# A change to a kernel

A Trainium2 kernel in raw Bass. Each change is traced through the code before it is run; then its result is given, and at the end why.

## The inputs

From the reference program:

~~~python
D_MODEL = 1024
BATCH = 1
SEQ = 2048
DEPTH = 1
DEC_BATCH = 8
DEC_SEQ = 16
PAST_LEN = 2048
CHUNK = 64
HEAD_DIM = 64
A_HEADS = 6
A_KV_HEADS = 2
A_GROUP = A_HEADS // A_KV_HEADS
WINDOW = 128
W_CHUNKS = WINDOW // CHUNK
B_HEADS = 6
B_CONV = 4
C_HEADS = 4
SB_BLOCK = 128
A_Q = A_HEADS * HEAD_DIM
A_KV = A_KV_HEADS * HEAD_DIM
B_W = B_HEADS * HEAD_DIM
C_W = C_HEADS * HEAD_DIM
MIX_W = A_Q + B_W + C_W
B_CONV_CH = 3 * B_W
IN_SIZES = (A_Q, A_KV, A_KV, B_CONV_CH, B_W, B_HEADS, B_HEADS, C_W, C_W, C_W)
IN_W = sum(IN_SIZES)
IN_SPLITS = tuple(sum(IN_SIZES[:i + 1]) for i in range(len(IN_SIZES) - 1))
D_FF = 2816
FFN_CONV = 3
N_MOD = 6
ALPHA = (2 * DEPTH) ** 0.25
BETA_INIT = (8 * DEPTH) ** -0.25
LN_EPS = 1e-5
RMS_EPS = 1e-6
NEG = -1e30
F32 = jnp.float32
kernel_name = "hybrid_streaming_encoder_step"
~~~

The reference program's inputs, by name, type and shape:

~~~text
x_prompt: float32 [1, 2048, 1024]
x_sample: float32 [8, 16, 1024]
c_prompt: float32 [1, 1024]
c_sample: float32 [8, 1024]
cache_a_k: float32 [1, 8, 128, 2, 64]
cache_a_v: float32 [1, 8, 128, 2, 64]
state_b_conv: float32 [1, 8, 3, 1152]
state_b_ssm: float32 [1, 8, 6, 64, 64]
cache_c_k: float32 [1, 8, 2048, 4, 64]
cache_c_v: float32 [1, 8, 2048, 4, 64]
state_ffn_conv: float32 [1, 8, 2, 2816]
ln_in_g: float32 [1024]
ln_in_b: float32 [1024]
w_ada: float32 [1, 1024, 6144]
b_ada: float32 [1, 6144]
w_in: float32 [1, 1024, 2956]
a_sinks: float32 [1, 6]
b_conv_w: float32 [1, 4, 1152]
b_a_log: float32 [1, 6]
b_dt_bias: float32 [1, 6]
b_norm_w: float32 [1, 64]
w_out: float32 [1, 1024, 1024]
ln1_g: float32 [1, 1024]
ln1_b: float32 [1, 1024]
w_gate: float32 [1, 1024, 2816]
w_up: float32 [1, 1024, 2816]
ffn_conv_w: float32 [1, 3, 2816]
w_down: float32 [1, 2816, 1024]
ln2_g: float32 [1, 1024]
ln2_b: float32 [1, 1024]
~~~

## The kernel

This version passes the check below. Parts that the changes do not touch are left out, as marked.

~~~python
from contextlib import ExitStack
import numpy as np
import concourse.bass as bass
from concourse import mybir
F32 = mybir.dt.float32
F32R = mybir.dt.float32r
BF16 = mybir.dt.bfloat16
ALU = mybir.AluOpType
ACT = mybir.ActivationFunctionType
AX = mybir.AxisListType
P = 128
D = 1024
DC = D // P
SEQ = 2048
DEC_B, DEC_T = 8, 16
TOKENS = SEQ + DEC_B * DEC_T
PAST = 2048
HD = 64
A_HEADS, A_KV, A_GROUP = 6, 2, 3
WINDOW = 128
B_HEADS, B_CONV = 6, 4
C_HEADS = 4
B_W = B_HEADS * HD
CONV_CH = 3 * B_W
IN_W = 2956
D_FF = 2816
FC = D_FF // P
FFN_CONV = 3
N_COND = 1 + DEC_B
# ... lines 30 to 32 left out
NEG = -1e30
LOG_EXP_TABLES = "natural_log_exp_and_others"
SIGMOID_TABLES = "sigmoid_and_others"
GROUP = 512
GT = GROUP // P
GROUPS = SEQ // GROUP
# ... lines 39 to 41 left out
ZBA_W = B_W + 2 * B_HEADS
CONV_CHUNKS = CONV_CH // P
QKT_AQ, QKT_AK, QKT_CQ, QKT_CK, QKT_N = 0, 3, 4, 6, 8
def signals(nc, ctx, stage, names):
    handles = {n: nc.alloc_semaphore(f"{stage}_{n}") for n in names.split()}
    ctx.callback(nc.clear_and_free_semaphores, list(handles.values()))
    return handles
def signal(nc, ctx, stage, name):
    return signals(nc, ctx, stage, name)[name]
def row_broadcast(row, n=P):
    return row.to_broadcast([n, row.shape[1]])
def build_constants(nc, K):
    with ExitStack() as ctx:
        ctx.callback(nc.all_engine_barrier)
        s = signals(nc, ctx, "constants", "filled")
        block = ctx.enter_context(nc.Block())
        @block.gpsimd
        def _(pool):
            pool.memset(K["ident"][:], 0.0)
            pool.memset(K["ones"][:], 1.0)
            pool.memset(K["sel"][:], 1.0).then_inc(s["filled"], 1)
            pool.wait_ge(s["filled"], 1)
            pool.affine_select(out=K["ident"][:], in_=K["ident"][:], compare_op=ALU.not_equal, fill=1.0,
                               base=0, pattern=[[-1, P]], channel_multiplier=1)
            pool.affine_select(out=K["sel"][:, 0, :], in_=K["sel"][:, 0, :], compare_op=ALU.is_equal,
                               fill=0.0, base=0, pattern=[[0, P]], channel_multiplier=1)
            pool.affine_select(out=K["sel"][:, 1, :], in_=K["sel"][:, 1, :], compare_op=ALU.is_equal,
                               fill=0.0, base=-1, pattern=[[-1, DEC_B], [0, DEC_T]],
                               channel_multiplier=1)
def layer_norm_stats(dve, x, stats, mean_var, tiles):
# ... lines 72 to 75 left out
    for t in range(tiles):
        last = dve.bn_aggr(mean_var[:, t, :], stats[:, t].rearrange("p a b -> p (a b)"))
    return last
def rstd_of(pool, rstd, variance, eps, minus_half):
# ... lines 80 to 86 stand in the diff
    LAST = FGROUPS - 1
    HIST = B_CONV - 1
    HR = DEC_B * HIST
    NL = HIST + HR
    TAIL = DEC_B * (HIST + DEC_T)
    QKS = (QKT_CK, QKT_CK + 1, QKT_AK, QKT_CQ, QKT_CQ + 1, 0, 1, 2)
    FEATS = CONV_CHUNKS + len(QKS)
    UNITS = FEATS + DC
    FIRST_W = C_HEADS * HD + P
    TOK_W = FIRST_W + ZBA_W
# ... lines 97 to 109 left out
    with ExitStack() as ctx:
        ctx.callback(nc.all_engine_barrier)
        sb = lambda name, shape: ctx.enter_context(nc.sbuf_tensor(name, shape, F32))
        ps = lambda name, shape: ctx.enter_context(nc.psum_tensor(name, shape, F32))
# ... lines 114 to 162 stand in the diff
        def _(sp):
            w_in = IN["w_in"][0]
            by_k = w_in.rearrange("(k p) n -> p k n", p=P)
            w_ada = IN["w_ada"][0].rearrange("(k p) n -> p k n", p=P)
            def load_ada_rows(a):
# ... lines 168 to 179 stand in the diff
                    sp.wait_ge(s["low_ready"], u - RAW + 1)
                if i >= FEATS:
                    k = i - FEATS
                    at = 0
                    for c0, width in ((CK0 + C_HEADS * HD, C_HEADS * HD), (AV0, P), (BZ0, ZBA_W)):
# ... lines 185 to 189 left out
                if i % 2 == 0:
                    c0 = BQKV0 + i // 2 * P
                elif QKS[i // 2] < QKT_AK:
                    for v in range(A_KV):
                        c0 = AQ0 + (v * A_GROUP + QKS[i // 2]) * HD
                        sp.dma_start(dst[:, :, v * HD:(v + 1) * HD], by_k[:, :, c0:c0 + HD]).then_inc(w_loaded[r], 16)
                    return
                else:
                    c0 = {QKT_AK: AK0, QKT_CQ: CQ0, QKT_CQ + 1: CQ0 + P, QKT_CK: CK0, QKT_CK + 1: CK0 + P}[QKS[i // 2]]
                sp.dma_start(dst, by_k[:, :, c0:c0 + P]).then_inc(w_loaded[r], 16)
            def store_feature(g, i):
                at = slice(g * FG, g * FG + tiles_of(g) * P)
# ... lines 202 to 209 left out
                if q >= QKT_CK:
                    sp.dma_start(S["qkT"][q, :, at], ck[:, q - QKT_CK, 0:width]).then_inc(ck_stored[q - QKT_CK], 16)
                else:
                    n = g * (len(QKS) - 2) + i // 2 - 2
                    sp.dma_start(S["qkT"][q, :, at], qk[:, n % 3, 0:width]).then_inc(qk_stored[n % 3], 16)
            def store_rows(g):
                tiles = tiles_of(g)
                at = slice(g * FG, g * FG + tiles * P)
                by_tile = lambda dst: dst.rearrange("(t p) d -> p t d", p=P)
                out = {(who, a): OUT[f"{who}_c_{a}"].rearrange("l b t h d -> (l b t) (h d)") for who in "ps" for a in "kv"}
                sp.wait_ge(s["ck_copied"], 2 * (g + 1))
                sp.wait_ge(s["tok_first"], g * FT + tiles)
# ... lines 222 to 235 stand in the diff
            for a in range(2 * DC):
                load_ada_rows(a)
                if a >= 2 * DC - RAW:
# ... lines 239 to 243 left out
            for g in range(FGROUPS):
                for i in range(UNITS):
                    u = g * UNITS + i
                    if g < 4 and i < DC:
                        load_ada((2 + g) * DC + i)
                    if u + RAW < N_UNITS:
# ... lines 250 to 269 stand in the diff
                if g < LAST:
                    pool.dma_start(x[:], IN["x_prompt"][0, g * FG:(g + 1) * FG, :].rearrange("(t p) d -> p t d", p=P)
                                   ).then_inc(s["x_loaded"], 16)
                else:
                    pool.dma_start(x[:, 0], IN["x_prompt"][0, g * FG:SEQ, :]).then_inc(s["x_loaded"], 16)
                    pool.dma_start(x[:, 1], IN["x_sample"].rearrange("b t d -> (b t) d")).then_inc(s["x_loaded"], 16)
            pool.dma_start(rows_in[0:B_CONV, 0:CONV_CH], IN["b_conv_w"][0]).then_inc(s["rows_loaded"], 16)
# ... lines 277 to 279 left out
            pool.dma_start(ln_g[:], row_broadcast(IN["ln_in_g"])).then_inc(s["lnrow_loaded"], 16)
            pool.dma_start(ln_b[:], row_broadcast(IN["ln_in_b"])).then_inc(s["lnrow_loaded"], 16)
# ... lines 282 to 284 left out
            for g in range(FGROUPS):
# ... lines 286 to 289 left out
                pool.wait_ge(s["x0_ready"], g * FT + tiles)
                pool.dma_start(S["x0"][g * FG:g * FG + tiles * P, :].rearrange("(t p) d -> p t d", p=P),
                               x[:, 0:tiles]).then_inc(s["x0_stored"], 16)
                if g < LAST:
                    pool.wait_ge(s["x0_stored"], 16 * (g + 1))
                    pool.wait_ge(s["turned"], (g + 1) * FT)
                    load_x(g + 1)
            pool.wait_ge(s["x0_stored"], 16 * FGROUPS)
        @block.tensor
        def _(pe):
# ... lines 300 to 312 stand in the diff
                                     columns[:, q * 512:(q + 1) * 512], start=(k == 0), stop=(k == DC - 1))
                last.then_inc(s["ada_used"], 1)
            def turn_mod():
                pe.wait_ge(s["mod_rows_ready"], 1)
                for i in range(4):
                    last = pe.transpose(ps_B[:, 4, i * P:(i + 1) * P], mod_rows[:, i * P:(i + 1) * P], K["ident"][:])
                last.then_inc(s["mod_turned"], 1)
            def ada_rows(a, bank):
# ... lines 321 to 327 stand in the diff
                pe.wait_ge(s["gate_added"], 2 * n + half + 1)
                for who in range(2):
                    last = pe.matmul(ps_B[:, banks[who], :], K["sel"][:, who, :], gate_rows[:, n, half * 512:half * 512 + 512],
                                     start=True, stop=True)
                last.then_inc(s["gate_ps"], 1)
            def turn(g, t):
                pe.wait_ge(s["x0_ready"], g * FT + t + 1)
# ... lines 335 to 366 left out
            for g in range(FGROUPS):
# ... lines 368 to 370 left out
                for i in range(UNITS):
# ... lines 372 to 388 left out
                    else:
# ... lines 390 to 397 left out
                        for t in range(tiles):
                            for j, (c0, c1) in enumerate(((0, FIRST_W), (FIRST_W, TOK_W))):
                                out = ps_B[:, 2 * t + j, 0:c1 - c0]
                                at = slice(t * P, (t + 1) * P)
# ... lines 402 to 441 left out
        def _(act):
# ... lines 443 to 447 left out
            def modulate(g, t):
# ... lines 449 to 451 left out
                else:
# ... lines 453 to 455 left out
                    for k in range(DC):
                        last = act.activation(h[:, n % 2, k, :], ps_B[:, turn_bank(t) + k // 4, k % 4 * P:(k % 4 + 1) * P],
                                              ACT.Identity, bias=K["modT"][:, 0, k, 0:1], scale=K["modT"][:, 1, k, 0:1])
                    last.then_inc(s["modulated"], 1)
                    act.drain()
                act.activation(hT_high[:, g % 2, :, t * P:(t + 1) * P], h[:, n % 2], ACT.Identity
# ... lines 462 to 468 stand in the diff
                    act.activation(tok[:, t, FIRST_W + B_W:TOK_W], ps_B[:, 2 * t + 1, B_W:ZBA_W], ACT.Identity
                                   ).then_inc(s["tok_second"], 1)
            act.wait_ge(s["cond_loaded"], 32)
            act.activation(cond_silu, cond, ACT.Silu).then_inc(s["silu_done"], 1)
# ... lines 473 to 477 left out
            for g in range(FGROUPS):
                tokens = tiles_of(g) * P
                own = tokens if g < LAST else tokens - P
# ... lines 481 to 519 left out
        def _(dve):
# ... lines 521 to 575 left out
            def add_gate(n, half):
# ... lines 577 to 579 left out
                at = slice(half * 512, half * 512 + 512)
# ... lines 581 to 587 left out
            def convolve(dst, src, f):
# ... lines 589 to 591 left out
                    else:
                        dve.drain()
                        last = dve.scalar_tensor_tensor(dst, src(j), taps[:, f, j:j + 1], dst, ALU.mult, ALU.add)
# ... lines 595 to 608 stand in the diff
            def conv_chunk(g, f):
                m = g * CONV_CHUNKS + f
                tokens = tiles_of(g) * P
                own = tokens if g < LAST else tokens - P
# ... lines 613 to 622 left out
                convolve(conv[:, b, 0:own], lambda j: raw[:, b, j:j + own], f).then_inc(s["conv_done"], 1)
# ... lines 624 to 639 left out
            for kind in (1, 4):
                at = slice(kind * DC, (kind + 1) * DC)
# ... lines 642 to 695 left out
            dve.sem_inc(s["last_kept"], 1)
# ... lines 697 to 700 left out
            dve.tensor_copy(rows_out[0:NL, 1024:CONV_CH], ps_B[0:NL, 2, 0:CONV_CH - 1024]).then_inc(s["last_ready"], 1)
# ... lines 702 to 707 left out
UP_PIECES = ((0, 364), (728, 364), (1456, 360))
UP_N = max(n for _, n in UP_PIECES)
UP_QUARTER = DC // 2 * P
UP_ROWS = FFN_CONV + DEC_B * (FFN_CONV - 1)
def early_up(nc, ctx, carried, first_group, early):
# ... lines 713 to 715 left out
    up = {"x_raw": chunk[:, 0:used].rearrange("p (k t) -> p k t", k=DC), "chunk_tail": chunk[:, used:], "mixT": mixT,
# ... lines 717 to 719 left out
          "raw": carried.enter_context(nc.sbuf_tensor("gate_raw", [P, 2 * (FFN_CONV - 1 + 2 * UP_N)], F32))}
# ... lines 721 to 728 left out
    half = DC // 2
# ... lines 730 to 740 left out
    half = DC // 2
# ... lines 742 to 745 left out
    n, half = UP_PIECES[piece][1], DC // 2
# ... lines 747 to 750 left out
    n, half = UP_PIECES[piece][1], DC // 2
# ... lines 752 to 758 left out
def stage_mix_out(nc, K, early, opening, w_sums, IN, S):
    TILES = TOKENS // P
    w_chunk, mixT, w_loaded, mix_loaded = (early[n] for n in ("w_chunk", "mixT", "w_loaded", "mix_loaded"))
    with ExitStack() as ctx:
        ctx.callback(nc.all_engine_barrier)
        sb = lambda name, shape: ctx.enter_context(nc.sbuf_tensor(name, shape, F32))
        ps = lambda name, shape: ctx.enter_context(nc.psum_tensor(name, shape, F32))
# ... lines 766 to 772 left out
        stats = sb("ln1_stats", [P, 1, 2, 6])
        mean_var = sb("ln1_mean_var", [P, 1, 2])
        rstd = sb("ln1_rstd", [P, 1])
        minus_half, eps = sb("ln1_minus_half", [P, 1]), sb("ln1_eps", [P, 1])
# ... lines 777 to 959 left out
        last = dve.tensor_tensor(split(hT, k), split(hT, k), by_sequence(kind, k), ALU.add)
    return last
def stage_ffn_up(nc, K, IN, S, opening, last_raw):
    HIST = FFN_CONV - 1
    HR = DEC_B * HIST
    PIECES, NMAX = UP_PIECES, UP_N
    PAIRS = FC // 2
    PER = 2 * PAIRS
# ... lines 968 to 974 left out
    with ExitStack() as ctx:
        ctx.callback(nc.all_engine_barrier)
        sb = lambda name, shape: ctx.enter_context(nc.sbuf_tensor(name, shape, F32))
        sb_r = lambda name, shape: ctx.enter_context(nc.sbuf_tensor(name, shape, F32R))
        ps = ctx.enter_context(nc.psum_tensor("ps_products", [P, 5, 512], F32))
# ... lines 980 to 992 left out
        conv = by_half(spare[:, 0:4 * NMAX])
# ... lines 994 to 1360 left out
def stage_ffn_down(nc, K, IN, OUT, S, opening, last_raw):
    HIST = FFN_CONV - 1
    NL = HIST + DEC_B * HIST
    TILES_OF = (4, 4, 4, 3, 2)
    FGROUPS, FT = len(TILES_OF), max(TILES_OF)
    RING, SPLIT = DOWN_RING, 4
    FG, STEPS = FT * P, 2 * FC
    BEFORE = [sum(TILES_OF[:it]) for it in range(FGROUPS + 1)]
    assert BEFORE[-1] * P == TOKENS
    with ExitStack() as ctx:
        ctx.callback(nc.all_engine_barrier)
        sb = lambda name, shape: ctx.enter_context(nc.sbuf_tensor(name, shape, F32))
        sb_r = lambda name, shape: ctx.enter_context(nc.sbuf_tensor(name, shape, F32R))
        ring, loaded = opening["down_ring"], opening["down_loaded"]
# ... lines 1375 to 1381 left out
        stats, mean_var = sb("ln2_stats", [P, FT, 2, 6]), sb("ln2_mean_var", [P, FT, 2])
        rstd = sb("ln2_rstd", [P, FT])
        minus_half, eps = sb("ln2_minus_half", [P, FT]), sb("ln2_eps", [P, FT])
# ... lines 1385 to 1439 left out
        def _(pe):
# ... lines 1441 to 1445 left out
            for n in range(FGROUPS * STEPS):
# ... lines 1447 to 1457 left out
                for t in range(tiles):
                    tok = slice(t * P, (t + 1) * P)
# ... lines 1460 to 1466 left out
        def _(act):
# ... lines 1468 to 1476 left out
            for n in range(FGROUPS * STEPS):
                round_step(n)
                if n in (1, 6):
                    part = int(n == 6)
                    c0, c1 = (0, 16 * P) if part == 0 else (16 * P, D_FF)
# ... lines 1482 to 1563 left out
def copy_first_part(pool, n, w_sums, IN, S):
    total, first, _ = weight_sum(n, IN, S)
    pool.dma_start(total, first).then_inc(w_sums[f"copied{n}"], 16)
ADDS = 8
def add_second_part(pool, n, part, w_sums, IN, S):
    total, _, second = weight_sum(n, IN, S)
# ... lines 1570 to 1576 stand in the diff
    SC = HD ** -0.5
    CACHE_AT, ROWS_AT = 3, 5
    with ExitStack() as ctx:
        ctx.callback(nc.all_engine_barrier)
        sb = lambda name, shape: ctx.enter_context(nc.sbuf_tensor(name, shape, F32))
        ps = lambda name, shape: ctx.enter_context(nc.psum_tensor(name, shape, F32))
        qT, kT = sb("aqT", [P, G, TOKENS]), sb("akT", [P, TOKENS])
        v_rows, v_late = sb("av_rows", [P, TILES, P]), sb("av_rows_late", [P, TILES + 1, P])
        p = sb("probs", [P, 2, A_KV, G, KEYS + 1])
# ... lines 1586 to 1592 stand in the diff
        s_kT, s_qT = sb("s_kT", [P, DEC_B, SKEYS]), sb("s_qT", [P, DEC_B, C])
        s_sink = sb("s_sink", [P, 1])
        s_p = sb("s_probs", [P, DEC_B, SKEYS + 1])
        s_top, s_neg_top, s_den = (sb(n, [P, DEC_B]) for n in ("s_top", "s_neg_top", "s_den"))
        s_pT, s_restT = sb("s_probsT", [P, DEC_B, P]), sb("s_probs_restT", [DEC_T, DEC_B, P])
        ak_rows = sb("ak_rows", [P, 2, P])
        ps_S = ps("ps_scores", [P, A_KV, 4, 256])
        ps_T = ps("ps_probsT", [P, A_KV, 512])
        ps_R = ps("ps_probs_restT", [P, 512])
        ps_O = ps("ps_window_out", [P, 512])
        s = signals(nc, ctx, "window", "sink_loaded sink_placed blank_ready scores_done bias_ready exps_done p_ready "
                             "turned turned_copied_dve turned_copied_act out_done mix_copied s_loaded cache_loaded "
# ... lines 1605 to 1628 stand in the diff
            sp.dma_start(qT[:, :, new], S["qkT"][QKT_AQ:QKT_AK, :, new].rearrange("g p t -> p g t")).then_inc(s["s_loaded"], 16)
            sp.dma_start(s_new_v[:], S["av"][new, :].rearrange("(b t) d -> t b d", b=DEC_B)).then_inc(s["s_loaded"], 16)
            rows = lambda a: a.rearrange("l b w h d -> (l b) w (h d)")
            keep = WINDOW - DEC_T
            sp.dma_start(rows(OUT["p_a_v"])[0], S["av"][SEQ - WINDOW:SEQ, :]).then_inc(s["moved"], 16)
# ... lines 1634 to 1638 left out
            def store(i):
                at = slice(i * PIECE, (i + 1) * PIECE)
                sp.wait_ge(s["mix_copied"], (i + 1) * PER)
                sp.dma_start(S["mixT"][0:G, :, at].rearrange("g p t -> p g t"), mix[:, :, at]).then_inc(s["mix_stored"], 16)
            store(0)
            sp.wait_ge(s["rows_ready"], 1)
            sp.dma_start(rows(OUT["p_a_k"])[0], ak_rows[:, 0]).then_inc(s["moved"], 16)
            for b in range(DEC_B):
                sp.dma_start(rows(OUT["s_a_k"])[b, keep:, :], ak_rows[b * DEC_T:(b + 1) * DEC_T, 1]).then_inc(s["moved"], 16)
            for i in range(1, PIECES):
                store(i)
            sp.wait_ge(s["s_mix_copied"], 1)
            sp.dma_start(S["mixT"][0:G, :, new].rearrange("g p t -> p g t"), mix[:, :, new]).then_inc(s["mix_stored"], 16)
            sp.wait_ge(s["moved"], 16 * (5 + DEC_B))
# ... lines 1653 to 1662 stand in the diff
            for h in range(A_HEADS):
                v, g = h // G, h % G
                r = slice(v * C + g * DEC_T, v * C + (g + 1) * DEC_T)
                pool.dma_start(s_sink[r], IN["a_sinks"][0:1, h:h + 1].to_broadcast([DEC_T, 1])).then_inc(s["sink_loaded"], 16)
            build_delta_masks(pool, M)
            for n in range(4):
                copy_first_part(pool, n, w_sums, IN, S)
        @block.tensor
# ... lines 1671 to 1677 stand in the diff
                    pe.wait_ge(s["exps_done"], 2 * t)
                for g in range(G):
                    for c in range(2):
                        q0, k0 = t * P + c * C, (t - 1) * P + c * C
# ... lines 1682 to 1689 stand in the diff
                pe.wait_ge(s["p_ready"], t * 2 + v + 1)
                if t and v == 0:
                    pe.wait_ge(s["turned_copied_dve"], t)
                    pe.wait_ge(s["turned_copied_act"], t)
                for g in range(G):
# ... lines 1695 to 1699 left out
            def weigh(t):
# ... lines 1701 to 1703 left out
                if t == 0:
                    pe.wait_ge(s["blank_ready"], 1)
                if t:
                    pe.wait_ge(s["mix_copied"], t)
                out = ps_O[:, 0:G * P].rearrange("d (g q) -> d g q", g=G)
                for c in range(2):
                    q = slice(c * C, (c + 1) * C)
# ... lines 1711 to 1724 stand in the diff
                pe.wait_ge(s["cache_loaded"], 32)
                pe.wait_ge(s["turned_copied_dve"], CACHE_AT + 1)
# ... lines 1727 to 1732 left out
            def turn_rows():
                pe.wait_ge(s["s_loaded"], 48)
                pe.wait_ge(loaded[PIECES - 1], 64)
# ... lines 1736 to 1788 left out
        def _(act):
# ... lines 1790 to 1831 left out
            for half in range(2):
                act.wait_ge(s["s_turned"], half + 1)
                act.activation(s_restT[:, half * 4:half * 4 + 4].rearrange("k b q -> k (b q)"),
                               ps_S[0:DEC_T, half].rearrange("k a n -> k (a n)")[:, 0:4 * P], ACT.Identity
# ... lines 1836 to 1842 stand in the diff
                last = dve.memset(ps_S[C:P, v, 0:G, 0:C], NEG)
            last.then_inc(s["sink_placed"], 1)
            def largest(t):
                b = t % 2
                dve.wait_ge(s["scores_done"], t + 1)
                for v in range(A_KV):
                    dve.tensor_reduce(top[:, b, v], ps_S[:, v, 0:G, 0:KEYS + 1], AX.X, ALU.max)
                    dve.drain()
                    dve.tensor_scalar(neg_top[:, b, v], top[:, b, v], -SC, None, ALU.mult).then_inc(s["bias_ready"], 1)
            def normalise(t, v):
                b = t % 2
                dve.wait_ge(s["exps_done"], t * 2 + v + 1)
                dve.reciprocal(den[:, b, v], den[:, b, v])
                dve.drain()
                dve.tensor_tensor(p[:, b, v, :, 0:KEYS], p[:, b, v, :, 0:KEYS],
                                  den[:, b, v].unsqueeze(2).to_broadcast([P, G, KEYS]), ALU.mult).then_inc(s["p_ready"], 1)
# ... lines 1859 to 1881 left out
            for t in range(TILES):
# ... lines 1883 to 1887 left out
                if t == ROWS_AT + 1:
                    copy_rows()
# ... lines 1890 to 1896 stand in the diff
            dve.wait_ge(s["s_scores_done"], 1)
            dve.tensor_reduce(s_top[:], ps_S[:, :, :, 0:SKEYS + 1].rearrange("p a b k -> p (a b) k"), AX.X, ALU.max)
# ... lines 1899 to 1912 left out
            dve.tensor_copy(mix[:, :, new].rearrange("d g (b t) -> d g b t", b=DEC_B),
                            ps_O[:].rearrange("d (b x) -> d b x", b=DEC_B)[:, :, 0:G * DEC_T].rearrange(
                                "d b (g t) -> d g b t", g=G)).then_inc(s["s_mix_copied"], 1)
# ... lines 1916 to 1921 left out
def early_stick(nc, ctx, carried):
    memory = carried.enter_context(nc.sbuf_tensor("first_group", [P, 4, 2 * GROUP], F32))
    parts = {"cqT": 2, "ckT": 2, "cv_rows": GT, "cv_step": GT}
    first = {n: memory[:, i].rearrange("p (a t) -> p a t", a=a) for i, (n, a) in enumerate(parts.items())}
# ... lines 1926 to 1931 stand in the diff
    BLOCKS = PIECE // P
    UNITS, ROWS, RING = DEC_B // 2, 32, 2
    W = H * HD
    SC = HD ** -0.5
    LEAD, REST = 6, 4
    pieces = []
    for t in range(TILES):
        for p in range(PAIRS):
            for j in reversed(range(t // GT + 1)):
                c0 = j * PIECE
# ... lines 1942 to 1944 left out
    parts = []
# ... lines 1946 to 1949 left out
    M = len(parts)
# ... lines 1951 to 1954 left out
        u, j, width = parts[m]
# ... lines 1956 to 1971 left out
    with ExitStack() as ctx:
        ctx.callback(nc.all_engine_barrier)
        sb = lambda name, shape: ctx.enter_context(nc.sbuf_tensor(name, shape, F32))
        ps = lambda name, shape: ctx.enter_context(nc.psum_tensor(name, shape, F32))
        half = lambda name, shape: ctx.enter_context(nc.sbuf_tensor(name, shape, BF16))
        by_group = lambda name, shape: [first_group[name]] + [sb(f"{name}{g}", shape) for g in range(1, GROUPS)]
        qT, kT = by_group("cqT", [P, PAIRS, GROUP]), by_group("ckT", [P, PAIRS, GROUP])
        v_rows, v_step = by_group("cv_rows", [P, GT, W]), by_group("cv_step", [P, GT, W])
# ... lines 1980 to 2004 left out
        ps_S = ps("ps_shared", [P, PIECE])
# ... lines 2006 to 2008 left out
        loaded = [first_group["loaded"]] + [signal(nc, ctx, "stick", f"qkv_loaded{g}") for g in range(1, GROUPS)]
# ... lines 2010 to 2013 left out
        def unit(n):
            t, p, c0, width, first, last = pieces[n]
# ... lines 2016 to 2018 left out
        def columns(m):
            u, j, width = parts[m]
            c0 = PAST if j is None else j * PIECE
            return c0, c0 + width
        @block.sync
        def _(sp):
            new = slice(SEQ, TOKENS)
            def load_group(g):
                at = slice(g * GROUP, (g + 1) * GROUP)
# ... lines 2028 to 2393 left out
    C, LEVELS = HD, DELTA_LEVELS
# ... lines 2395 to 2434 left out
    H, J, C = B_HEADS, B_HEADS // 2, HD
# ... lines 2436 to 2442 left out
        sb = lambda name, shape: ctx.enter_context(nc.sbuf_tensor(name, shape, F32))
# ... lines 2444 to 2447 left out
        zba = sb("d_zba", [P, SLOTS, ZBA_W])
# ... lines 2449 to 2479 left out
        eps = sb("d_eps", [P, 1])
# ... lines 2481 to 2492 left out
        loaded = [signal(nc, ctx, "delta", f"d_loaded{b}") for b in range(SLOTS)]
# ... lines 2494 to 3234 left out
def constants(nc, ctx):
    shapes = {"ident": [P, P], "ones": [P, P],
              "modT": [P, 4, DC, N_COND], "gates": [P, 2, 2, D]}
    return {n: ctx.enter_context(nc.sbuf_tensor(f"const_{n}", s, F32)) for n, s in shapes.items()}
def program(nc, IN, OUT, S):
# ... lines 3240 to 3254 stand in the diff
            opening = early_up(nc, ctx, carried, first_group, early)
            stage_mix_out(nc, K, early, opening, w_sums, IN, S)
            last_raw = carried.enter_context(nc.sbuf_tensor("ffn_last_raw", [P, FC, (FFN_CONV - 1) * (1 + DEC_B)], F32))
            stage_ffn_up(nc, K, IN, S, opening, last_raw)
            stage_ffn_down(nc, K, IN, OUT, S, opening, last_raw)
# ... lines 3260 to 3267 left out
def kernel(**inputs):
# ... lines 3269 to 3278 left out
    outs = {name: nc.dram_tensor(f"out_{name}", shape, F32, kind="ExternalOutput").ap()
# ... lines 3280 to 3283 left out
~~~

## The check

Each version is built for the chip and then run in the instruction-level simulator with its race detector on. The run must end, and the outputs must be finite and agree with the reference within bounds. A version can fail by a data race, a semaphore race, a deadlock, NaN or inf, wrong values, a read of memory that it has not written, or a refusal by the build. The simulator fills memory that was never written with NaN and refuses most reads of bytes that still belong to an earlier tile.

## Change 1, to the kernel above

~~~diff
--- before.py
+++ after.py
@@ -80,7 +80,7 @@
     pool.tensor_tensor(rstd, variance, eps, ALU.add)
     pool.drain()
     return pool.tensor_tensor(rstd, rstd, minus_half, ALU.pow)
-def stage_front(nc, K, IN, OUT, S):
+def stage_front(nc, K, ada_memory, first_piece, stores, IN, OUT, S):
     FT, RAW, SPLIT, ADA = 3, 4, 3, 5
     FG = FT * P
     FGROUPS = (TOKENS // P + FT - 1) // FT
@@ -114,49 +114,50 @@
         sb_r = lambda name, shape: ctx.enter_context(nc.sbuf_tensor(name, shape, F32R))
         w = sb("w_in_ring", [P, RAW, D])
         w_high, w_low = (sb_r(f"w_in_{n}", [P, SPLIT, D]) for n in ("high", "low"))
-        ada = sb("w_ada_ring", [P, ADA, DC, P])
-        x = sb("x_group", [P, FT, D])
+        last_ada = sb("w_ada_last", [P, DC, P])
         h = sb("h_tile", [P, 2, DC, P])
         hT_high, hT_low = (sb_r(f"hT_{n}", [P, 2, DC, FG]) for n in ("high", "low"))
         raw = sb("conv_raw", [P, 3, HIST + FG])
         raw_s = sb("conv_raw_samples", [P, 3, DEC_B, HIST + DEC_T])
         conv = sb("conv_sum", [P, 3, FG])
-        conv_act = sb("conv_act", [P, 3, FG])
-        qk = sb("qk_stage", [P, 3, FG])
-        ck = sb("ck_stage", [P, 2, FG])
-        ck_rows = sb("ck_rows", [P, FT, C_HEADS * HD])
-        tok = sb("token_stage", [P, FT, TOK_W])
         ln_g, ln_b = sb("ln_in_g_rows", [P, D]), sb("ln_in_b_rows", [P, D])
         taps = sb("conv_taps", [P, CONV_CHUNKS, B_CONV])
         hist = sb("conv_hist", [P, CONV_CHUNKS, HIST])
         hist_s = sb("conv_hist_samples", [P, CONV_CHUNKS, HR])
         last_raw = sb("conv_last_raw", [P, CONV_CHUNKS, NL])
         gate_rows = sb("gate_rows", [N_COND, 2, D])
-        rows_in = tok[:].rearrange("p t d -> p (t d)")
-        rows_out = x[:].rearrange("p t d -> p (t d)")
-        cond, cond_silu = gate_rows[:, 0], gate_rows[:, 1]
+        stats = sb("ln_stats", [P, FT, 2, 6])
+        mean_var = sb("ln_mean_var", [P, FT, 2])
+        rstd = sb("ln_rstd", [P, FT])
+        minus_half, eps = sb("minus_half", [P, FT]), sb("ln_eps", [P, FT])
         condT = sb("condT", [P, DC, MOD_ROWS])
         mod_rows = sb("mod_rows", [P, 512])
         bias_rows = sb("b_ada_rows", [6 * DC, P])
         biasT = sb("b_ada_T", [P, 6 * DC])
-        stats = sb("ln_stats", [P, FT, 2, 6])
-        mean_var = sb("ln_mean_var", [P, FT, 2])
-        rstd = sb("ln_rstd", [P, FT])
-        minus_half, eps = sb("minus_half", [P, FT]), sb("ln_eps", [P, FT])
+        x = sb("x_group", [P, FT, D])
+        conv_act = sb("conv_act", [P, 3, FG])
+        qk = sb("qk_stage", [P, 3, FG])
+        ck = sb("ck_stage", [P, 2, FG])
+        ck_rows = sb("ck_rows", [P, FT, C_HEADS * HD])
+        tok = sb("token_stage", [P, FT, TOK_W])
+        rows_in = tok[:].rearrange("p t d -> p (t d)")
+        rows_out = x[:].rearrange("p t d -> p (t d)")
+        cond, cond_silu = gate_rows[:, 0], gate_rows[:, 1]
         ps_F = ps("ps_feature", [P, 2, 512])
         ps_B = ps("ps_token", [P, 6, 512])
         s = signals(nc, ctx, "front", "rows_loaded x_loaded cond_loaded bias_loaded gate_bias_loaded lnrow_loaded x0_stored "
                              "silu_done taps_ps taps_ready cond_ps cond_ready ada_used mod_rows_ready mod_turned mod_ready gate_added gate_ps "
                              "gate_copied stats_done rstd_done x0_ready turned modulated h_high_ready hT_ready "
                              "sample_modulated high_ready low_ready unit_used feat_copied conv_done conv_act_done "
-                             "ck_ps ck_copied tok_first tok_second tok_stored ck_rows_stored last_kept last_ps "
-                             "last_ready rows_stored")
+                             "ck_ps ck_copied tok_first tok_second last_kept last_ps last_ready")
+        tok_stored, ck_rows_stored, rows_stored = (stores[n] for n in ("tok", "ck_rows", "rows"))
         w_loaded = [signal(nc, ctx, "front", f"w_loaded{r}") for r in range(RAW)]
         ada_loaded = [signal(nc, ctx, "front", f"ada_loaded{r}") for r in range(ADA)]
-        conv_stored = [signal(nc, ctx, "front", f"conv_stored{r}") for r in range(3)]
-        qk_stored = [signal(nc, ctx, "front", f"qk_stored{r}") for r in range(3)]
-        ck_stored = [signal(nc, ctx, "front", f"ck_stored{r}") for r in range(2)]
+        conv_stored, qk_stored, ck_stored = (stores[n] for n in ("conv", "qk", "ck"))
         block = ctx.enter_context(nc.Block())
+        def ada(a):
+            r = a % ADA
+            return ada_memory[:, r * D:(r + 1) * D].rearrange("p (k c) -> p k c", c=P) if r < ADA - 1 else last_ada[:]
         def turn_bank(t):
             return 2 * (t % 2)
         @block.sync
@@ -168,12 +169,12 @@
                 k, half = a // 2, a % 2
                 if a >= ADA:
                     sp.wait_ge(s["ada_used"], a - ADA + 1)
-                sp.dma_start(ada[:, a % ADA].rearrange("p k c -> p (k c)"),
+                sp.dma_start(ada(a).rearrange("p k c -> p (k c)"),
                              IN["w_ada"][0, k * P:(k + 1) * P, half * D:(half + 1) * D]).then_inc(ada_loaded[a % ADA], 16)
             def load_ada(a):
                 c0 = KINDS[a // DC] * D + a % DC * P
                 sp.wait_ge(s["ada_used"], a - ADA + 1)
-                sp.dma_start(ada[:, a % ADA], w_ada[:, :, c0:c0 + P]).then_inc(ada_loaded[a % ADA], 16)
+                sp.dma_start(ada(a), w_ada[:, :, c0:c0 + P]).then_inc(ada_loaded[a % ADA], 16)
             def load_unit(u):
                 i, r = u % UNITS, u % RAW
                 if u >= RAW:
@@ -222,14 +223,14 @@
                 sp.wait_ge(s["tok_second"], g * FT + tiles)
                 mine = tiles if g < LAST else tiles - 1
                 own = slice(g * FG, g * FG + mine * P)
-                sp.dma_start(by_tile(S["cv"][at, :]), tok[:, 0:tiles, 0:256]).then_inc(s["tok_stored"], 16)
-                sp.dma_start(by_tile(S["av"][at, :]), tok[:, 0:tiles, 256:FIRST_W]).then_inc(s["tok_stored"], 16)
-                sp.dma_start(by_tile(S["zba"][at, :]), tok[:, 0:tiles, FIRST_W:TOK_W]).then_inc(s["tok_stored"], 16)
-                sp.dma_start(by_tile(out["p", "v"][own, :]), tok[:, 0:mine, 0:256]).then_inc(s["tok_stored"], 16)
-                sp.dma_start(by_tile(out["p", "k"][own, :]), ck_rows[:, 0:mine]).then_inc(s["ck_rows_stored"], 16)
+                sp.dma_start(by_tile(S["cv"][at, :]), tok[:, 0:tiles, 0:256]).then_inc(tok_stored, 16)
+                sp.dma_start(by_tile(S["av"][at, :]), tok[:, 0:tiles, 256:FIRST_W]).then_inc(tok_stored, 16)
+                sp.dma_start(by_tile(S["zba"][at, :]), tok[:, 0:tiles, FIRST_W:TOK_W]).then_inc(tok_stored, 16)
+                sp.dma_start(by_tile(out["p", "v"][own, :]), tok[:, 0:mine, 0:256]).then_inc(tok_stored, 16)
+                sp.dma_start(by_tile(out["p", "k"][own, :]), ck_rows[:, 0:mine]).then_inc(ck_rows_stored, 16)
                 if g == LAST:
-                    sp.dma_start(out["s", "v"], tok[:, mine, 0:256]).then_inc(s["tok_stored"], 16)
-                    sp.dma_start(out["s", "k"], ck_rows[:, mine]).then_inc(s["ck_rows_stored"], 16)
+                    sp.dma_start(out["s", "v"], tok[:, mine, 0:256]).then_inc(tok_stored, 16)
+                    sp.dma_start(out["s", "k"], ck_rows[:, mine]).then_inc(ck_rows_stored, 16)
             sp.dma_start(cond[0:1, :], IN["c_prompt"]).then_inc(s["cond_loaded"], 16)
             sp.dma_start(cond[1:N_COND, :], IN["c_sample"]).then_inc(s["cond_loaded"], 16)
             sp.dma_start(bias_rows[:], IN["b_ada"].rearrange("o (r c) -> (o r) c", c=P)).then_inc(s["bias_loaded"], 16)
@@ -250,20 +251,18 @@
                         load_unit(u + RAW)
                     if g and i == 3:
                         store_rows(g - 1)
+                    if g == LAST and i == DC:
+                        sp.wait_ge(s["ada_used"], 6 * DC)
+                        for r in range(3):
+                            sp.wait_ge(qk_stored[r], 16 * 4)
+                        sp.wait_ge(tok_stored, 16 * 4 * 2)
+                        load_first_piece(sp, first_piece, IN, S)
                     if 3 <= i < FEATS + 3:
                         store_feature(g, i - 3)
             store_rows(LAST)
             sp.wait_ge(s["last_ready"], 1)
-            sp.dma_start(OUT["p_b_conv"].rearrange("l b t c -> (l b t) c"), rows_out[0:HIST, 0:CONV_CH]).then_inc(s["rows_stored"], 16)
-            sp.dma_start(OUT["s_b_conv"].rearrange("l b t c -> (l b t) c"), rows_out[HIST:NL, 0:CONV_CH]).then_inc(s["rows_stored"], 16)
-            sp.wait_ge(s["rows_stored"], 32)
-            for r in range(3):
-                sp.wait_ge(conv_stored[r], 16 * (FGROUPS * CONV_CHUNKS // 3))
-                sp.wait_ge(qk_stored[r], 16 * (FGROUPS * (len(QKS) - 2) // 3))
-            for r in range(2):
-                sp.wait_ge(ck_stored[r], 16 * FGROUPS)
-            sp.wait_ge(s["tok_stored"], 16 * (4 * FGROUPS + 1))
-            sp.wait_ge(s["ck_rows_stored"], 16 * (FGROUPS + 1))
+            sp.dma_start(OUT["p_b_conv"].rearrange("l b t c -> (l b t) c"), rows_out[0:HIST, 0:CONV_CH]).then_inc(rows_stored, 16)
+            sp.dma_start(OUT["s_b_conv"].rearrange("l b t c -> (l b t) c"), rows_out[HIST:NL, 0:CONV_CH]).then_inc(rows_stored, 16)
         @block.gpsimd
         def _(pool):
             def load_x(g):
@@ -300,13 +299,13 @@
             def ada_columns(a, bank):
                 pe.wait_ge(ada_loaded[a % ADA], 16 * (a // ADA + 1))
                 for k in range(DC):
-                    last = pe.matmul(ps_B[:, bank, a % DC * N_COND:(a % DC + 1) * N_COND], ada[:, a % ADA, k, :],
+                    last = pe.matmul(ps_B[:, bank, a % DC * N_COND:(a % DC + 1) * N_COND], ada(a)[:, k, :],
                                      condT[:, k, 0:N_COND], start=(k == 0), stop=(k == DC - 1))
                 last.then_inc(s["ada_used"], 1)
             def ada_first(a):
                 k, half = a // 2, a % 2
                 pe.wait_ge(ada_loaded[a % ADA], 16 * (a // ADA + 1))
-                columns = ada[:, a % ADA].rearrange("p k c -> p (k c)")
+                columns = ada(a).rearrange("p k c -> p (k c)")
                 for q in range(2):
                     part = half * 2 + q
                     last = pe.matmul(ps_F[part * MOD_ROWS:(part + 1) * MOD_ROWS, 0, :], condT[:, k, :],
@@ -321,7 +320,7 @@
                 pe.wait_ge(ada_loaded[a % ADA], 16 * (a // ADA + 1))
                 q = a % 4
                 for k in range(DC):
-                    last = pe.matmul(ps_B[0:N_COND, bank, q * P:(q + 1) * P], condT[:, k, 0:N_COND], ada[:, a % ADA, k, :],
+                    last = pe.matmul(ps_B[0:N_COND, bank, q * P:(q + 1) * P], condT[:, k, 0:N_COND], ada(a)[:, k, :],
                                      start=(k == 0), stop=(k == DC - 1))
                 last.then_inc(s["ada_used"], 1)
             def spread(n, half, banks):
@@ -462,7 +461,7 @@
                                ).then_inc(s["h_high_ready"], 1)
             def finish_rows(g):
                 if g:
-                    act.wait_ge(s["tok_stored"], 64 * g)
+                    act.wait_ge(tok_stored, 64 * g)
                 act.wait_ge(s["unit_used"], (g + 1) * UNITS)
                 for t in range(tiles_of(g)):
                     act.activation(tok[:, t, FIRST_W:FIRST_W + B_W], ps_B[:, 2 * t + 1, 0:B_W], ACT.Silu)
@@ -595,14 +594,14 @@
                 return last
             def finish_first(g):
                 if g:
-                    dve.wait_ge(s["tok_stored"], 64 * g)
+                    dve.wait_ge(tok_stored, 64 * g)
                 dve.wait_ge(s["unit_used"], (g + 1) * UNITS)
                 for t in range(tiles_of(g)):
                     dve.tensor_copy(tok[:, t, 0:FIRST_W], ps_B[:, 2 * t, 0:FIRST_W]).then_inc(s["tok_first"], 1)
             def copy_ck(g, c):
                 tiles = tiles_of(g)
                 if g and c == 0:
-                    dve.wait_ge(s["ck_rows_stored"], 16 * g)
+                    dve.wait_ge(ck_rows_stored, 16 * g)
                 dve.wait_ge(s["ck_ps"], 2 * g + c + 1)
                 dve.tensor_copy(ck_rows[:, 0:tiles, c * P:(c + 1) * P],
                                 ps_B[:, 2 + c, 0:tiles * P].rearrange("p (t f) -> p t f", f=P)).then_inc(s["ck_copied"], 1)
@@ -1570,7 +1569,7 @@
     rows = slice(part * total.shape[0] // ADDS, (part + 1) * total.shape[0] // ADDS)
     pool.wait_ge(w_sums[f"copied{n}"], 16)
     pool.dma_start(total[rows], second[rows], accum_op=ALU.add, max_dma_last_dim=4 * D_FF // 2).then_inc(w_sums["added"], 16)
-def stage_window(nc, K, M, w_sums, IN, OUT, S):
+def stage_window(nc, K, M, first_piece, stores, w_sums, IN, OUT, S):
     TILES, PIECE = SEQ // P, 512
     PIECES, PER = SEQ // PIECE, PIECE // P
     G, C, KEYS, SKEYS = A_GROUP, HD, 3 * HD, WINDOW + DEC_T
@@ -1586,7 +1585,7 @@
         pT = sb("probsT", [P, 2, A_KV, G, P])
         restT = sb("probs_restT", [P, 2, G, P])
         mix = sb("mixA", [P, G, TOKENS])
-        sink = sb("sink_rows", [P, A_HEADS])
+        sink = first_piece["sink"][:, 0]
         top, neg_top, den = (sb(n, [P, 2, A_KV, G]) for n in ("top", "neg_top", "den"))
         s_cache_k, s_cache_v = sb("s_cache_k", [P, DEC_B, P]), sb("s_cache_v", [P, DEC_B, P])
         s_new_v = sb("s_new_v", [DEC_T, DEC_B, P])
@@ -1605,24 +1604,43 @@
                              "cache_turned cache_copied_dve cache_copied_act s_q_ready s_sink_placed s_scores_done "
                              "s_bias_ready s_exps_done s_p_ready s_turned s_copied_dve s_copied_act s_out_done s_mix_copied "
                              "rows_ps rows_ready moved mix_stored")
-        loaded = [signal(nc, ctx, "window", f"qkv_loaded{i}") for i in range(PIECES)]
+        loaded = [first_piece["loaded"]] + [signal(nc, ctx, "window", f"qkv_loaded{i}") for i in range(1, PIECES)]
         block = ctx.enter_context(nc.Block())
         new = slice(SEQ, TOKENS)
+        def queries(r, g, q0):
+            return first_piece["qT"][r, g, q0:q0 + C] if q0 < PIECE else qT[r, g, q0:q0 + C]
+        def keys_of(r, t, k0, k1):
+            return first_piece["kT"][r, 0, k0:k1] if t < PER else kT[r, k0:k1]
+        def values(r, t, f):
+            return first_piece["v_rows"][r, t, f] if t < PER else v_rows[r, t, f]
+        def late_values(r, t, f):
+            return first_piece["v_late"][r, t, f] if t <= PER else v_late[r, t, f]
         def sink_column(v):
             return ps_S[:, v, 0:G, KEYS]
         @block.sync
         def _(sp):
-            for i in range(PIECES):
+            for r in range(3):
+                sp.wait_ge(stores["qk"][r], 16 * 8)
+            sp.wait_ge(stores["tok"], 16 * 4 * 5)
+            for i in range(1, PIECES):
+                if i == PIECES - 1:
+                    for r in range(3):
+                        sp.wait_ge(stores["qk"][r], 16 * 12)
+                        sp.wait_ge(stores["conv"][r], 16 * 18)
+                    for r in range(2):
+                        sp.wait_ge(stores["ck"][r], 16 * 6)
+                    sp.wait_ge(stores["tok"], 16 * (4 * 6 + 1))
+                    sp.wait_ge(stores["ck_rows"], 16 * (6 + 1))
+                    sp.wait_ge(stores["rows"], 32)
                 at, tiles = slice(i * PIECE, (i + 1) * PIECE), slice(i * PER, (i + 1) * PER)
-                sp.dma_start(kT[:, at], S["qkT"][QKT_AK, :, at]).then_inc(loaded[i], 16)
+                known = slice(i * PIECE - (P if i == 1 else 0), (i + 1) * PIECE)
+                sp.dma_start(kT[:, known], S["qkT"][QKT_AK, :, known]).then_inc(loaded[i], 16)
                 sp.dma_start(qT[:, :, at], S["qkT"][QKT_AQ:QKT_AK, :, at].rearrange("g p t -> p g t")).then_inc(loaded[i], 16)
-                if i == 0:
-                    sp.dma_start(v_late[C:P, 0, :], S["av"][0:C, :]).then_inc(loaded[i], 16)
                 sp.dma_start(v_rows[:, tiles], S["av"][at, :].rearrange("(n p) d -> p n d", p=P)).then_inc(loaded[i], 16)
                 sp.dma_start(v_late[:, i * PER + 1:(i + 1) * PER + 1],
                              S["av"][i * PIECE + C:(i + 1) * PIECE + C, :].rearrange("(n p) d -> p n d", p=P)
                              ).then_inc(loaded[i], 16)
-                if i == 0:
+                if i == 1:
                     for name, dst in (("cache_a_k", s_cache_k), ("cache_a_v", s_cache_v)):
                         sp.dma_start(dst[:], IN[name][0].rearrange("b w h d -> w b (h d)")).then_inc(s["cache_loaded"], 16)
             sp.dma_start(kT[:, new], S["qkT"][QKT_AK, :, new]).then_inc(s["s_loaded"], 16)
@@ -1653,10 +1671,9 @@
             sp.wait_ge(s["mix_stored"], 16 * (PIECES + 1))
         @block.gpsimd
         def _(pool):
-            pool.dma_start(sink[:], row_broadcast(IN["a_sinks"])).then_inc(s["sink_loaded"], 16)
             pool.memset(s_qT[:], 0.0)
             pool.memset(s_sink[:], 0.0)
-            pool.memset(v_late[0:C, 0, :], 0.0)
+            pool.memset(first_piece["v_late"][0:C, 0, :], 0.0)
             pool.drain()
             pool.sem_inc(s["blank_ready"], 1)
             pool.wait_ge(s["blank_ready"], 1)
@@ -1671,7 +1688,7 @@
         def _(pe):
             def scores(t):
                 if t % PER == 0:
-                    pe.wait_ge(loaded[t // PER], 80 if t == 0 else 64)
+                    pe.wait_ge(loaded[t // PER], 96 if t == 0 else 64)
                 if t == 0:
                     pe.wait_ge(s["sink_placed"], 1)
                 else:
@@ -1682,8 +1699,8 @@
                         first = max(0, -k0)
                         for v in range(A_KV):
                             r = slice(v * C, (v + 1) * C)
-                            last = pe.matmul(ps_S[c * C:(c + 1) * C, v, g, first:KEYS], qT[r, g, q0:q0 + C],
-                                             kT[r, k0 + first:k0 + KEYS], start=True, stop=True)
+                            last = pe.matmul(ps_S[c * C:(c + 1) * C, v, g, first:KEYS], queries(r, g, q0),
+                                             keys_of(r, t, k0 + first, k0 + KEYS), start=True, stop=True)
                 last.then_inc(s["scores_done"], 1)
             def turn(t, v):
                 b = t % 2
@@ -1711,14 +1728,14 @@
                     if t or c:
                         for v in range(A_KV):
                             f = slice(v * C, (v + 1) * C)
-                            keys = v_late[:, t, f] if c else v_rows[:, t - 1, f]
+                            keys = late_values(slice(0, P), t, f) if c else values(slice(0, P), t - 1, f)
                             pe.matmul(out[f, :, q], keys, pT[:, b, v, :, q], start=True, stop=False)
                     for v in range(A_KV):
                         f = slice(v * C, (v + 1) * C)
                         if c == 0:
-                            keys = v_rows[f, t, f] if v == 0 else v_late[f, t, f]
+                            keys = values(f, t, f) if v == 0 else late_values(f, t, f)
                         else:
-                            keys = v_late[f, t + 1, f] if v == 0 else v_rows[f, t, f]
+                            keys = late_values(f, t + 1, f) if v == 0 else values(f, t, f)
                         last = pe.matmul(out[f, :, q], keys, restT[f, b, :, q], start=not (t or c), stop=True)
                 last.then_inc(s["out_done"], 1)
             def turn_cache():
@@ -1836,7 +1853,7 @@
                                ).then_inc(s["s_copied_act"], 1)
         @block.vector
         def _(dve):
-            dve.wait_ge(s["sink_loaded"], 16)
+            dve.wait_ge(first_piece["loaded"], 96)
             for v in range(A_KV):
                 dve.tensor_scalar(sink_column(v), sink[:, v * G:(v + 1) * G], 1.0 / SC, None, ALU.mult)
                 dve.memset(ps_S[0:C, v, 0:G, 0:2 * C], NEG)
@@ -1890,7 +1907,7 @@
                     sample_operands()
                 for v in range(A_KV):
                     normalise(t, v)
-            dve.wait_ge(s["sink_loaded"], 16 * (1 + A_HEADS))
+            dve.wait_ge(s["sink_loaded"], 16 * A_HEADS)
             dve.tensor_scalar(ps_S[:, :, :, SKEYS], s_sink[:].unsqueeze(2).to_broadcast([P, A_KV, 4]), 1.0 / SC, None, ALU.mult
                               ).then_inc(s["s_sink_placed"], 1)
             copy_turned(TILES - 1)
@@ -1926,6 +1943,28 @@
     first["memory"] = memory[:].rearrange("p n d -> p (n d)")
     first["loaded"] = signal(nc, ctx, "early", "qkv_loaded_first")
     return first
+FIRST_PIECE = 512
+def early_window(nc, ctx, first_group):
+    memory, tiles = first_group["memory"], FIRST_PIECE // P
+    at, piece = 0, {}
+    for name, parts, width in (("kT", 1, FIRST_PIECE), ("qT", A_GROUP, FIRST_PIECE), ("v_rows", tiles, P),
+                               ("v_late", tiles + 1, P), ("sink", 1, A_HEADS)):
+        piece[name] = memory[:, at:at + parts * width].rearrange("p (a t) -> p a t", a=parts)
+        at += parts * width
+    piece["loaded"] = signal(nc, ctx, "early_window", "piece_loaded")
+    return piece
+def load_first_piece(sp, piece, IN, S):
+    at, half, done = slice(0, FIRST_PIECE), P // 2, piece["loaded"]
+    sp.dma_start(piece["kT"][:, 0], S["qkT"][QKT_AK, :, at]).then_inc(done, 16)
+    sp.dma_start(piece["qT"], S["qkT"][QKT_AQ:QKT_AK, :, at].rearrange("g p t -> p g t")).then_inc(done, 16)
+    sp.dma_start(piece["v_late"][half:P, 0, :], S["av"][0:half, :]).then_inc(done, 16)
+    sp.dma_start(piece["v_rows"], S["av"][at, :].rearrange("(n p) d -> p n d", p=P)).then_inc(done, 16)
+    sp.dma_start(piece["v_late"][:, 1:], S["av"][half:FIRST_PIECE + half, :].rearrange("(n p) d -> p n d", p=P)).then_inc(done, 16)
+    sp.dma_start(piece["sink"][:, 0], row_broadcast(IN["a_sinks"])).then_inc(done, 16)
+def front_stores(nc, ctx):
+    stores = {n: [signal(nc, ctx, "front_out", f"{n}_stored{r}") for r in range(k)] for n, k in (("conv", 3), ("qk", 3), ("ck", 2))}
+    stores |= {n: signal(nc, ctx, "front_out", f"{n}_stored") for n in ("tok", "ck_rows", "rows")}
+    return stores
 def stage_stick(nc, K, first_group, early, IN, S):
     H, PAIRS, PIECE = C_HEADS, 2, 512
     TILES = SEQ // P
@@ -3240,15 +3279,16 @@
     with ExitStack() as ctx:
         K = constants(nc, ctx)
         w_sums = weight_sums(nc, ctx)
-        with ExitStack() as selection:
-            K["sel"] = selection.enter_context(nc.sbuf_tensor("const_sel", [N_COND, 2, P], F32))
-            build_constants(nc, K)
-            stage_front(nc, K, IN, OUT, S)
         with ExitStack() as carried:
             first_group = early_stick(nc, ctx, carried)
+            first_piece, stores = early_window(nc, ctx, first_group), front_stores(nc, ctx)
+            with ExitStack() as selection:
+                K["sel"] = selection.enter_context(nc.sbuf_tensor("const_sel", [N_COND, 2, P], F32))
+                build_constants(nc, K)
+                stage_front(nc, K, first_group["memory"], first_piece, stores, IN, OUT, S)
             with ExitStack() as masks:
                 M = delta_masks(nc, masks)
-                stage_window(nc, K, M, w_sums, IN, OUT, S)
+                stage_window(nc, K, M, first_piece, stores, w_sums, IN, OUT, S)
                 stage_delta(nc, K, M, first_group, w_sums, IN, OUT, S)
             early = early_mix(nc, ctx, carried)
             stage_stick(nc, K, first_group, early, IN, S)
~~~

### Trace

1. Hunks, in order.
- `stage_front` gains `ada_memory`, `first_piece` and `stores`.
- The `ada` ring becomes four slots of `ada_memory` plus `last_ada`. `x`, `conv_act`, `qk`, `ck`, `ck_rows` and `tok` move to the end of the allocations. The store semaphores come from `stores`.
- Ada loads and matmuls go through `ada(a)`. `store_rows` uses the new handles.
- At `g == LAST and i == DC`, SP waits and calls `load_first_piece`. The waits at the end of front are removed.
- ACT and DVE rename their `tok_stored` and `ck_rows_stored` waits.
- `stage_window` takes piece 0 and the sinks from `first_piece`. SP waits on `stores` before pieces 1 and 3. PE reads through helpers, the wait is 96, and the DVE sink waits change.
- New `early_window`, `load_first_piece` and `front_stores`. `program` opens `carried` earlier.

2. Space. The old ring was 5*8*128 = 5120 floats. The new one is 4096 (`first_group`, [4, 1024]) plus 1024 (`last_ada`), so front's total does not change. In bytes, taking the unseen `MOD_ROWS` as 32: constants 128+128+288+4096 = 4640 floats; carried memory 4096; `sel` 256; front proper 43234. The sum is 52226 floats = 208904 bytes, under about 212,800, and equal to front's total in the passing version. Window already ran with `first_group` open and loses the 6-float sink tensor.

3. Ada slots. For a = 0..4, r is 0..4: columns 0, 1024, 2048, 3072, then `last_ada[:]`. a = 5 returns to slot 0 and waits `ada_used` >= 1. a = 47 uses slot 2 and waits 43. Each view is [P, 8, 128] fp32 in SBUF, legal as stationary or moving operand and as a DMA target. The four slots end at 4096, the buffer's end.

4. Does the first piece overwrite ada data still in use? The loads number 2*DC = 16 rows, then g = 0..3 with i = 0..7 give a = 16..47, 48 in all. `sp.wait_ge(s["ada_used"], 6 * DC)` is 48, the last use. Each PE use waited for its own load, so earlier DMA writes into the region are ordered as well.

5. Could that wait hang? SP stands at g = 5, i = 8 and has already issued units through local unit 12, `store_rows(4)` and feature stores through i = 4. The last ada load went out at g = 3, i = 7. PE's exact place for ada item 47 is in omitted lines. The ring's pace, with load 47 demanding 43 uses during group 3, puts the rest two groups ahead of this wait. Nothing printed ties the last five uses to later SP work.

6. Does `load_first_piece` read written DRAM? Groups hold 384 tokens, so groups 0 and 1 cover 0..767. Each group makes six `qk` stores, two per slot, so four per slot is 64: `16 * 4`. Tok makes four per group, so 128 covers two. The furthest row read is 575. Can later increments fill the count early? Tok stores of group 2 need `tok_first`, whose producer waits `64 * g` = 128, so the first eight have landed. The matching guard on `qk` slot copies is unseen. At this point groups 0 and 1 are three groups old.

7. Piece layout: kT 0..511, qT 512..2047, v_rows 2048..2559, v_late 2560..3199, sink 3200..3205, all below 4096. Six DMAs add 96, and both PE and DVE wait for 96. Full counts are required for landed data, and 96 needs all six. The Pool memset of `v_late[0:C, 0]` touches partitions 0..63, while the DMA wrote 64..127 of that tile; `blank_ready` gates its reader at t = 0.

8. Window indices. t = 0, c = 0: k0 = -128, first = 128, keys 0..63. t = 3, c = 1: k0 = 320, end 512, inside the piece. t = 4, c = 0: keys 384..575 from `kT`, and piece 1 loads `known` = 384..1023. Values: t = 4 reads t-1 = 3 from the piece and tile 4 from `v_rows`. Late tile 4 is in the piece (`[:, 1:]` fills 1..4), and tile 5 comes from piece 1 (5..8). t = 15 reads late tile 16, filled by piece 3. Each later piece issues four DMAs, 64. Every tile used has a writer under the right name.

9. Window DRAM order. Per-slot qk 8 means four groups, tokens to 1535; pieces 1 and 2 end at 1535. Tok 20 means five groups, rows to 1919; piece 2's late read ends at 1599. Group 5's tok stores start only after 320, so the 320 wait cannot be met by them. Before piece 3: qk 36/3 = 12, conv 54/3 = 18, ck 6, tok 25, ck_rows 7, rows two DMAs = 32. These equal the removed waits. `p_a_v` and the sample loads come after them on SP, and delta comes after the window barrier.

10. The removed waits also protected SBUF sources: are `x` (as `rows_out`), `conv_act`, `qk`, `ck`, `ck_rows` and `tok` overwritten while their stores fly? Measured from the end of carried memory, they occupy floats 34238..43489. Window buffers start after the masks. Cumulative ends: kT 8704, v_late 12928, probs 15244, mix 24076, caches and new v 27184, s_qT 28848, s_sink 28849, s_p 30009, s_restT 32081, ak_rows 32337.

11. Without masks everything ends 1901 floats below `x`. The mask size is in omitted lines. With more than 1901 floats, the buffers reaching `x` first are `ak_rows`, then `s_restT`, `s_pT` and `s_p`. `turn_rows` waits `s_loaded` 48 and `loaded[PIECES - 1]`, both issued after every store wait. The sample scores need the sample loads too. The highest buffer written early is `s_qT`/`s_sink` through Pool's memsets, ending at 28849, so the masks would have to exceed 5389 floats to collide. That leaves a residual risk that no printed line removes.

12. Semaphore lifetimes. `stores` and the piece's `loaded` are registered on the outer `ctx`, so front's exit does not clear them while stores fly. `x0_stored` is still waited for in Pool. Eleven store signals plus one piece signal live longer; the counts in later stages are unseen.

13. Sinks. The old first Pool DMA and its 16 are gone. Six head DMAs give `16 * A_HEADS` = 96 on `sink_loaded`. `sink[:, v * G:(v + 1) * G]` is a [P, 3] SBUF input, and the output stays fp32 PSUM.

14. Weighing. Counts, indices and ownership agree. The riskiest new access is an early window write, `pool.memset(s_sink[:], 0.0)`, against front's in-flight store sources. The moved allocations, starting at `x = sb("x_group", ...)`, keep it apart unless the masks are very large. For DRAM, the waits before piece 3 close the last reads. The forecast is a pass, with a data race through the unseen mask size as the main alternative.

Verdict before the run: it passes the check (chance of passing: 83 in 100).

### Result

The version passed the check. It also gave the right result on a Trainium2 chip.

## Why change 1 passed

A near version failed with a data race:

~~~text
PsumBankConflict: PSUM bank conflict (core 0): PE WRITE(ps_scores) and the earlier DVE WRITE(ps_scores) both use PSUM bank 0, partitions 0-31, and nothing orders them: the earlier instruction is DVE instruction #707 and engine PE is only synchronized with DVE instructions through #706.
Prior Instruction I-8714 : DVE TensorScalarPtr wait:S[early_window_piece_loaded]>=96 out=[dt.float32@ps_scores_set+192:[[2048, 128], [256, 3]]] in=[dt.float32@first_group_set+3200:[[4096, 128], [1, 3]], 8] op0=AluOpType.mult reverse0=False op1=AluOpType.bypass reverse1=False apply_transpose=False is_tensor_scalar_addr=False is_scalar_tensor_tensor=False is_tensor_tensor_scan=False negate_second_output=False 
[cut]
~~~

From that version to this one:

~~~diff
--- before.py
+++ after.py
@@ -1600,5 +1600,5 @@
         ps_R = ps("ps_probs_restT", [P, 512])
         ps_O = ps("ps_window_out", [P, 512])
-        s = signals(nc, ctx, "window", "sink_loaded scores_blank blank_ready scores_done bias_ready exps_done p_ready "
+        s = signals(nc, ctx, "window", "sink_loaded sink_placed blank_ready scores_done bias_ready exps_done p_ready "
                              "turned turned_copied_dve turned_copied_act out_done mix_copied s_loaded cache_loaded "
                              "cache_turned cache_copied_dve cache_copied_act s_q_ready s_sink_placed s_scores_done "
@@ -1691,5 +1691,5 @@
                     pe.wait_ge(loaded[t // PER], 96 if t == 0 else 64)
                 if t == 0:
-                    pe.wait_ge(s["scores_blank"], 1)
+                    pe.wait_ge(s["sink_placed"], 1)
                 else:
                     pe.wait_ge(s["exps_done"], 2 * t)
@@ -1854,12 +1854,10 @@
         @block.vector
         def _(dve):
-            for v in range(A_KV):
-                dve.memset(ps_S[0:C, v, 0:G, 0:2 * C], NEG)
-                last = dve.memset(ps_S[C:P, v, 0:G, 0:C], NEG)
-            last.then_inc(s["scores_blank"], 1)
             dve.wait_ge(first_piece["loaded"], 96)
             for v in range(A_KV):
                 dve.tensor_scalar(sink_column(v), sink[:, v * G:(v + 1) * G], 1.0 / SC, None, ALU.mult)
-            dve.drain()
+                dve.memset(ps_S[0:C, v, 0:G, 0:2 * C], NEG)
+                last = dve.memset(ps_S[C:P, v, 0:G, 0:C], NEG)
+            last.then_inc(s["sink_placed"], 1)
             def largest(t):
                 b = t % 2
~~~

The change makes the DVE sink write depend on data carried from the previous stage: `dve.wait_ge(first_piece["loaded"], 96)` now precedes `dve.tensor_scalar(sink_column(v), ...)`. That write lands in `ps_scores` column 192, in banks that PE fills with scores. The version stays ordered because both `tensor_scalar` writes precede the last memset, `last.then_inc(s["sink_placed"], 1)` sits on that memset, and PE's `scores(0)` runs `pe.wait_ge(s["sink_placed"], 1)`.

The near version did the memsets first, signalled `scores_blank`, and only then waited for the piece and wrote the sinks. Of DVE's signals, PE waited for `scores_blank` alone. The message names that pair: DVE #707, the `TensorScalarPtr` reading `first_group_set+3200`, against a PE write in bank 0, partitions 0-31, with PE synchronized only through #706. The `dve.drain()` after it gives PE no signal.

The deciding rule is in the message and in the PSUM skill page: two engines on one bank and quadrant need ordering, even at different columns. The page says that such a collision on the chip raises an error and mostly drops the DVE write; for the near version that is not run.

The other new dependencies, the store counts before `load_first_piece` and before pieces 1 and 3 and `ada_used` at `6 * DC`, also hold.

The trace in hindsight. Steps 3, 4 and 7 to 9 carried the forecast: ring slots, 48 ada uses, 96 for the piece, and the store counts all recount correctly. The PSUM order that the near version broke was never traced: step 13 checked only the sink's count and operand, and step 14 chose `pool.memset(s_sink[:], 0.0)` as the riskiest access.

Step 6 is false in "three groups old": at g = 5, group 1 is four groups back and group 0 five; only group 1's row stores were issued in g = 2, three back.

Step 2 guessed `MOD_ROWS` as 32. Steps 5, 6, 11 and 12 rested on left-out lines: PE's ada position, the `qk` guard, mask size and semaphore total. The passing run found no hang or refusal and reported no overlap race; the chip result was also right.

To carry over. When an operand's load moves to another stage and an engine's wait for it changes, check that the semaphore releasing PE is incremented after every DVE write to the shared PSUM bank and quadrant, the late small ones included.
